# A change to a kernel

A Trainium2 kernel in Tile for eight cores. Each change is traced through the code before it is run; then its result is given, and at the end why.

## The inputs

From the reference program:

~~~python
D_MODEL = 1024
BATCH = 1
SEQ = 256
DEPTH = 2
GRID_W = 64
CTX_LEN = 256
N_MOD = 9
D_FF = 2816
NA_HEADS = 8
NA_HEAD_DIM = 64
NA_WIDTH = NA_HEADS * NA_HEAD_DIM
NA_KH = 8
NA_KW = 16
POOL_WINDOWS = (2, 4, 8, 16)
POOL_GROUPS = len(POOL_WINDOWS)
POOL_WIDTH = D_MODEL - NA_WIDTH
POOL_GROUP_DIM = POOL_WIDTH // POOL_GROUPS
EVEN_IN_WIDTH = 3 * NA_WIDTH + POOL_WIDTH
EVEN_MIX_WIDTH = NA_WIDTH + POOL_WIDTH
CONV_WIDTH = D_MODEL
CONV_K = 3
N_EVEN = (DEPTH + 1) // 2
N_ODD = DEPTH // 2
RMS_EPS = 1e-6
NEG_INF = -1e30
kernel_name = "hybrid_natten_pool_shortconv_dit"
_drawn_inputs = setup_float32
def setup_float32(seed: int = 0) -> dict:
    key = jax.random.key(0)
    ks = jax.random.split(key, 18)
    D = D_MODEL
    def nrm(k, shape, s):
        return jax.random.normal(k, shape, jnp.float32) * s
    return {
        "x": nrm(ks[0], (BATCH, SEQ, D), 1.0),
        "c": nrm(ks[1], (BATCH, D), 1.0),
        "ctx": nrm(ks[2], (BATCH, CTX_LEN, D), 1.0),
        "c_ctx": nrm(ks[3], (D,), 1.0),
        "mod_w": nrm(ks[4], (DEPTH, D, N_MOD * D), 0.5 * D ** -0.5),
        "mod_b": nrm(ks[5], (DEPTH, N_MOD * D), 0.01),
        "norm_g": 1.0 + nrm(ks[6], (DEPTH, 3, D), 0.02),
        "ffn_w13": nrm(ks[7], (DEPTH, 2, D, 2 * D_FF), D ** -0.5),
        "ffn_w2": nrm(ks[8], (DEPTH, 2, D_FF, D), D_FF ** -0.5),
        "even_w_in": nrm(ks[9], (N_EVEN, D, EVEN_IN_WIDTH), D ** -0.5),
        "even_w_out": nrm(ks[10], (N_EVEN, EVEN_MIX_WIDTH, D), EVEN_MIX_WIDTH ** -0.5),
        "na_rpb": nrm(ks[11], (N_EVEN, NA_HEADS, 2 * NA_KH - 1, 2 * NA_KW - 1), 0.1),
        "pool_w": nrm(ks[12], (N_EVEN, POOL_GROUPS, POOL_GROUP_DIM, POOL_GROUP_DIM), POOL_GROUP_DIM ** -0.5),
        "pool_scale": 1.0 + nrm(ks[13], (N_EVEN, POOL_WIDTH), 0.1),
        "conv_w_in": nrm(ks[14], (N_ODD, D, 3 * CONV_WIDTH), D ** -0.5),
        "conv_w": nrm(ks[15], (N_ODD, CONV_K, CONV_WIDTH), CONV_K ** -0.5),
        "conv_w_out": nrm(ks[16], (N_ODD, CONV_WIDTH, D), CONV_WIDTH ** -0.5),
        "final_g": 1.0 + nrm(ks[17], (D,), 0.02),
    }
def setup_float32(seed=0):
    import zlib
    import numpy as np
    out = dict(_drawn_inputs(seed))
    spreads = {}
    factors = {'mod_b': 3.06, 'norm_g': 3.816, 'na_rpb': 8.0, 'final_g': 2.892}
    for name, (base, spread) in spreads.items():
        noise = np.random.default_rng([zlib.crc32(name.encode()), seed]).standard_normal(out[name].shape)
        drawn = base * np.exp(spread * noise) if base else spread * noise
        out[name] = jnp.asarray(drawn.astype(out[name].dtype))
    for name, factor in factors.items():
        out[name] = (out[name] * factor).astype(out[name].dtype)
    return out
def setup_inputs():
    return {k: jnp.asarray(v).astype(jnp.bfloat16) for k, v in setup_float32(0).items()}
~~~

## The kernel

This version passes the check below.

~~~python
import numpy as np
import ml_dtypes
from concourse import bass, mybir
BF = mybir.dt.bfloat16
F32 = mybir.dt.float32
FP = mybir.dt.float16
I32 = mybir.dt.int32
ACT = mybir.ActivationFunctionType
ALU = mybir.AluOpType
AX = mybir.AxisListType
ALL = ("core_a", "core_b", "hbm")
EPS = 1e-6
NEG = -1e30
HID = 352
MW = [128, 128, 96]
def input_shard_spec():
    return {
        "ffn_w2": (None, None, ALL, None),
        "na_rpb": (None, ALL, None, None),
        "pool_w": (None, ("core_a", "core_b"), "hbm", None),
        "pool_scale": (None, ("core_a", "core_b")),
        "conv_w": (None, None, ALL),
        "conv_w_out": (None, ALL, None),
    }
def _consts():
    ident = np.eye(128, dtype=np.float32)
    anti = ident[::-1]
    sel = np.zeros((128, 16), np.float32)
    sel[np.arange(128), np.arange(128) % 16] = 1.0
    c = np.arange(64)
    start = np.clip(c - 8, 0, 48)
    ok = (c[None, :] >= start[:, None]) & (c[None, :] < start[:, None] + 16)
    m = np.where(ok, 0.0, NEG).astype(np.float32)
    mask = np.zeros((128, 4, 64), np.float32)
    for p in range(128):
        mask[p] = m[63 - (p % 64)][None]
    a = np.zeros((4, 256, 256), np.float32)
    t = np.arange(256)
    for g, w in enumerate((2, 4, 8, 16)):
        lo = np.clip(t - w // 2, 0, 256)
        hi = np.clip(t - w // 2 + w, 0, 256)
        for i in range(256):
            a[g, lo[i]:hi[i], i] = 1.0 / (hi[i] - lo[i])
            a[g, i, i] -= 1.0
    base = np.concatenate([ident, anti, sel, mask.reshape(128, 256)], axis=1)
    return base.astype(ml_dtypes.bfloat16), a.astype(ml_dtypes.bfloat16)
def kernel(tc, ins, outs):
    nc = tc.nc
    out = outs[0]
    V, S, G, T, Q = nc.vector, nc.scalar, nc.gpsimd, nc.tensor, nc.sync
    pid = Q.partition_id()
    base_np, pool_np = _consts()
    base_c = nc.inline_tensor(base_np, name="base_const")
    pool_c = nc.inline_tensor(pool_np, name="pool_const")
    scr = nc.dram_tensor("rpb_scratch", [7, 128], BF)
    with (
        tc.sbuf_pool(name="wp", bufs=1) as wp,
        tc.sbuf_pool(name="mwp", bufs=2) as mwp,
        tc.sbuf_pool(name="cm", bufs=1) as cm,
        tc.sbuf_pool(name="wk", bufs=2) as wk,
        tc.psum_pool(name="ps", bufs=1) as pp,
    ):
        rcv = [cm.tile([128, 1024], BF, name=f"rcv{i}") for i in range(8)]
        hnb = [cm.tile([128, 8, 8, 16], FP, name=f"hn{i}") for i in range(10)]
        mdr = [cm.tile([128, 24, 2], F32, name=f"mdr{i}") for i in range(6)]
        fin = [cm.tile([128, 1024], BF, name=f"fin{i}") for i in range(2)]
        shared = [t[:] for t in rcv + hnb + mdr + fin]
        groups = [list(range(8))]
        with tc.collective(replica_groups=groups, shared_outs=shared, sems=38) as cc:
            nsem = [0]
            def bcast(dst, src, **kw):
                sem = cc.sems[nsem[0]]
                nsem[0] += 1
                inc = cc.remote_dma_broadcast_einops(dst, src, remote_sem=sem, **kw)
                cc.wait_inc(sem, inc, acquire=[dst])
            def psum(tag, shape, dt=F32):
                return pp.tile(shape, dt, name="ps_" + tag, tag=tag)
            rowsA = wk.tile([16, 128], BF, name="rowsA", bufs=1)
            Q.dma_start(out=rowsA[0:8, :], in_=ins["c"][0].rearrange("(k p) -> k p", p=128))
            S.dma_start(out=rowsA[8:16, :], in_=ins["c_ctx"][:].rearrange("(k p) -> k p", p=128))
            base = cm.tile([128, 528], BF, name="base")
            G.dma_start(out=base[:], in_=base_c[:])
            ident, anti, sel, maskc = base[:, 0:128], base[:, 128:256], base[:, 256:272], base[:, 272:528]
            identh = cm.tile([128, 128], FP, name="identh")
            V.tensor_copy(identh[:], ident)
            mwt = {}
            def load_mw(l, g, after=None):
                t = mwp.tile([128, 8, 384], BF, name="mw", tag="mw")
                v = ins["mod_w"][l].rearrange("(k p) n -> p k n", p=128)
                Q.dma_start(out=t[:], in_=v[:, :, bass.ds(pid * 384 + 3072 * g, 384)])
                mwt[l, g] = t
            load_mw(0, 0)
            xin = wk.tile([64, 1024], BF, name="xin", bufs=1)
            for c4 in range(4):
                src = ins["x"] if c4 < 2 else ins["ctx"]
                Q.dma_start(out=xin[16 * c4:16 * c4 + 16, :],
                            in_=src[0, bass.ds(pid * 16 + 128 * (c4 % 2), 16), :])
            rowsB = wk.tile([128, 128], BF, name="rowsB", bufs=1)
            S.dma_start(out=rowsB[0:72, :], in_=ins["mod_b"][0].rearrange("(k p) -> k p", p=128))
            S.dma_start(out=rowsB[72:120, :], in_=ins["norm_g"].rearrange("l g (k p) -> (l g k) p", p=128))
            S.dma_start(out=rowsB[120:128, :], in_=ins["final_g"][:].rearrange("(k p) -> k p", p=128))
            rowsC = wk.tile([76, 128], BF, name="rowsC", bufs=1)
            S.dma_start(out=rowsC[0:72, :], in_=ins["mod_b"][1].rearrange("(k p) -> k p", p=128))
            S.dma_start(out=rowsC[72:75, :], in_=ins["conv_w"][0])
            S.dma_start(out=rowsC[75:76, :], in_=ins["pool_scale"][:, :])
            w13t, w2t = {}, {}
            def load_ffn(l, i):
                t = wp.tile([128, 8, 2 * HID], BF, name=f"w13_{l}{i}")
                v = ins["ffn_w13"][l, i].rearrange("(k p) n -> p k n", p=128)
                Q.dma_start(out=t[:, :, 0:HID], in_=v[:, :, bass.ds(pid * HID, HID)])
                Q.dma_start(out=t[:, :, HID:2 * HID], in_=v[:, :, bass.ds(pid * HID + 2816, HID)])
                u = wp.tile([128, 3, 1024], BF, name=f"w2_{l}{i}")
                w = ins["ffn_w2"][l, i]
                Q.dma_start(out=u[:, 0:2, :], in_=w[0:256].rearrange("(j p) n -> p j n", p=128))
                Q.dma_start(out=u[0:96, 2, :], in_=w[256:352])
                w13t[l, i], w2t[l, i] = t, u
            ones = cm.tile([128, 128], BF, name="ones")
            V.memset(ones[:], 1.0 / 1024.0)
            pA = psum("m", [128, 16], BF)
            T.transpose(pA[:], rowsA[:], ident[0:16, 0:16])
            scf = cm.tile([128, 8, 2], F32, name="scf")
            S.activation(scf[:].rearrange("p k s -> p s k"), pA[:].rearrange("p (s k) -> p s k", s=2), ACT.Silu)
            sc = cm.tile([128, 8, 2, 2], BF, name="sc")
            V.tensor_copy(sc[:, :, 0, :], scf[:])
            V.tensor_tensor(sc[:, :, 1, :], scf[:], sc[:, :, 0, :], ALU.subtract)
            pB = psum("m", [128, 128], BF)
            T.transpose(pB[:], rowsB[:], ident)
            colB = cm.tile([128, 128], F32, name="colB")
            V.tensor_copy(colB[:], pB[:])
            pC = psum("m", [128, 76], BF)
            T.transpose(pC[:], rowsC[:], ident[0:76, 0:76])
            colC = cm.tile([128, 76], F32, name="colC")
            V.tensor_copy(colC[:], pC[:])
            gcol = lambda l, i: colB[:, 72 + (l * 3 + i) * 8:72 + (l * 3 + i) * 8 + 8]
            fg = colB[:, 120:128]
            md = {}
            def mods(l, g):
                t = mwt[l, g]
                pm = psum("m", [128, 3, 2, 2])
                for j in range(3):
                    for k in range(8):
                        T.matmul(pm[:, j], lhsT=t[:, k, j * 128:(j + 1) * 128], rhs=sc[:, k],
                                 start=k == 0, stop=k == 7)
                pay = wk.tile([128, 3, 2], F32, name="mpay", tag="mpay")
                V.tensor_copy(pay[:], pm[:, :, 0, :])
                V.tensor_tensor(pay[:], pay[:], pm[:, :, 1, :], ALU.add)
                i = l * 3 + g
                bcast(mdr[i][:], pay[:], repeat="R p j s -> S p (R j) s")
                m = cm.tile([128, 24, 2], F32, name=f"md{i}")
                bsrc = (colB if l == 0 else colC)[:, 24 * g:24 * g + 24]
                V.tensor_tensor(m[:], mdr[i][:], bsrc.unsqueeze(2).to_broadcast([128, 24, 2]), ALU.add)
                n = 2 if (l == 0 and g < 2) else 1
                gs = cm.tile([128, 2, 8], F32, name=f"gs{i}")
                for s in range(n):
                    V.scalar_tensor_tensor(gs[:, s, :], m[:, 8:16, s], 1.0, gcol(l, g), ALU.add, ALU.mult)
                gt = cm.tile([128, 2, 8], F32, name=f"gt{i}")
                for s in range(n):
                    V.tensor_scalar(gt[:, s, :], m[:, 16:24, s], 1.0 if g == 1 else 0.5, None, ALU.mult)
                md[l, g] = (gs, m, gt)
            def bk(ap):
                return ap.unsqueeze(2).to_broadcast([128, 8, 16])
            def rstd(stat, n):
                v = wk.tile([128, n], F32, name="nv", tag=f"nv{n}")
                V.tensor_scalar(v[:], stat, EPS, None, ALU.add)
                y = wk.tile([128, n], F32, name="ny", tag=f"ny{n}")
                V.tensor_scalar(y[:].bitcast(I32), v[:].bitcast(I32), -0.5, 1597463007.0, ALU.mult, ALU.add)
                for _ in range(2):
                    a = wk.tile([128, n], F32, name="na", tag=f"na{n}")
                    V.tensor_tensor(a[:], y[:], y[:], ALU.mult)
                    b = wk.tile([128, n], F32, name="nb", tag=f"nb{n}")
                    V.scalar_tensor_tensor(b[:], a[:], -0.5, v[:], ALU.mult, ALU.mult)
                    y2 = wk.tile([128, n], F32, name="ny", tag=f"ny{n}")
                    V.scalar_tensor_tensor(y2[:], b[:], 1.5, y[:], ALU.add, ALU.mult)
                    y = y2
                return y
            nh = [0]
            def send_hn(z):
                i = nh[0] % 10
                nh[0] += 1
                bcast(hnb[i][:], z, repeat="R p k t -> S p R k t")
                return hnb[i]
            def norm_send(xn, s, lg):
                sq = wk.tile([128, 8, 16], BF, name="sq", tag="sq")
                S.activation(sq[:], xn, ACT.Square)
                st = psum("st", [128, 16])
                for k in range(8):
                    T.matmul(st[:], lhsT=ones[:], rhs=sq[:, k, :], start=k == 0, stop=k == 7)
                gs, m, _ = md[lg]
                xg = wk.tile([128, 8, 16], F32, name="xg", tag="xg")
                V.tensor_tensor(xg[:], xn, bk(gs[:, s, :]), ALU.mult)
                r = rstd(st[:], 16)
                xr = wk.tile([128, 8, 16], F32, name="xr", tag="xr")
                V.tensor_tensor(xr[:], xg[:], r[:].unsqueeze(1).to_broadcast([128, 8, 16]), ALU.mult)
                z = wk.tile([128, 8, 16], FP, name="z", tag="z", bufs=4)
                V.tensor_tensor(z[:], xr[:], bk(m[:, 0:8, s]), ALU.add)
                return send_hn(z[:])
            nr = [0]
            def a2a(ysb):
                i = nr[0] % 8
                nr[0] += 1
                bcast(rcv[i][:], ysb, rearrange="R (S t) d -> S (R t) d")
                return rcv[i]
            def residual(x_old, r, gate, name):
                ps = psum("s", [128, 8, 16])
                for k in range(8):
                    T.matmul(ps[:, k, :], lhsT=r[:, k * 128:(k + 1) * 128], rhs=sel, start=True, stop=True)
                t1 = wk.tile([128, 8, 16], F32, name="t1", tag="t1")
                V.tensor_tensor(t1[:], ps[:], bk(gate), ALU.mult)
                xn = cm.tile([128, 8, 16], F32, name=name)
                V.tensor_tensor(xn[:], t1[:], x_old, ALU.add)
                return xn
            def evict_y(y0, y1):
                ysb = wk.tile([128, 1024], BF, name="ysb", tag="ysb", bufs=3)
                S.copy(ysb[:, 0:512], y0[:])
                V.tensor_copy(ysb[:, 512:1024], y1[:])
                return a2a(ysb[:])
            def ffn(hn, l, i):
                w13, w2 = w13t[l, i], w2t[l, i]
                hs = []
                for m in range(3):
                    mp = MW[m]
                    ps = psum(f"ab{m}", [128, 2, 128])
                    for ab in range(2):
                        for k in range(8):
                            T.matmul(ps[0:mp, ab, :], lhsT=w13[:, k, ab * HID + m * 128:ab * HID + m * 128 + mp],
                                     rhs=hn[:, :, k, :], start=k == 0, stop=k == 7)
                    sa = wk.tile([128, 128], F32, name="sa", tag=f"sa{m}")
                    S.activation(sa[0:mp, :], ps[0:mp, 0, :], ACT.Silu)
                    h = wk.tile([128, 128], BF, name="h", tag=f"h{m}")
                    V.tensor_tensor(h[0:mp, :], sa[0:mp, :], ps[0:mp, 1, :], ALU.mult)
                    hs.append(h)
                ys = []
                for n in range(2):
                    y = psum(f"y{n}", [128, 512])
                    for m in range(3):
                        mp = MW[m]
                        T.matmul(y[:], lhsT=hs[m][0:mp, :], rhs=w2[0:mp, m, n * 512:(n + 1) * 512],
                                 start=m == 0, stop=m == 2)
                    ys.append(y)
                return evict_y(*ys)
            mods(0, 0)
            load_ffn(0, 0)
            pX = psum("y0", [128, 8, 64], BF)
            for k in range(8):
                T.transpose(pX[:, k, :], xin[:, k * 128:(k + 1) * 128], ident[0:64, 0:64])
            xr4 = cm.tile([128, 4, 8, 16], F32, name="xr4")
            V.tensor_copy(xr4[:].rearrange("p c k t -> p k c t"), pX[:].rearrange("p k (c t) -> p k c t", c=4))
            sq4 = wk.tile([128, 4, 8, 16], BF, name="sq4", bufs=1)
            S.activation(sq4[:], xr4[:], ACT.Square)
            st4 = psum("st", [128, 64])
            for k in range(8):
                T.matmul(st4[:], lhsT=ones[:], rhs=sq4[:, :, k, :], start=k == 0, stop=k == 7)
            r4 = rstd(st4[:], 64)
            xn4 = wk.tile([128, 4, 8, 16], F32, name="xn4", bufs=1)
            V.tensor_tensor(xn4[:], xr4[:],
                            r4[:].rearrange("p (c t) -> p c t", c=4).unsqueeze(2).to_broadcast([128, 4, 8, 16]),
                            ALU.mult)
            hn0 = [None] * 4
            gs, m, _ = md[0, 0]
            for c4 in (2, 3, 0, 1):
                s = c4 // 2
                xg = wk.tile([128, 8, 16], F32, name="xg", tag="xg")
                V.tensor_tensor(xg[:], xn4[:, c4], bk(gs[:, s, :]), ALU.mult)
                z = wk.tile([128, 8, 16], FP, name="z", tag="z", bufs=4)
                V.tensor_tensor(z[:], xg[:], bk(m[:, 0:8, s]), ALU.add)
                hn0[c4] = send_hn(z[:])
            xres = [xr4[:, c4] for c4 in range(4)]
            load_mw(0, 1)
            ev = ins["even_w_in"][0].rearrange("(k p) n -> p k n", p=128)
            wqu = wp.tile([128, 8, 128], BF, name="wqu")
            wkv = wp.tile([128, 8, 128], BF, name="wkv")
            Q.dma_start(out=wkv[:, :, 0:64], in_=ev[:, :, bass.ds(pid * 64 + 512, 64)])
            Q.dma_start(out=wkv[:, :, 64:128], in_=ev[:, :, bass.ds(pid * 64 + 1024, 64)])
            Q.dma_start(out=wqu[:, :, 0:64], in_=ev[:, :, bass.ds(pid * 64, 64)])
            Q.dma_start(out=wqu[:, :, 64:128], in_=ev[:, :, bass.ds(pid * 64 + 1536, 64)])
            wcomb = wp.tile([128, 1024], BF, name="wcomb")
            Q.dma_start(out=wcomb[0:64, :], in_=ins["even_w_out"][0, bass.ds(pid * 64, 64), :])
            wop = wp.tile([128, 1024], BF, name="wop")
            pq = Q.snap(pid // 2)
            Q.dma_start(out=wop[:], in_=ins["even_w_out"][0, bass.ds(pq * 128 + 512, 128), :])
            pmat = wp.tile([128, 2, 256], BF, name="pmat")
            Q.dma_start(out=pmat[:], in_=pool_c[bass.ds(pq, 1), :, :].rearrange("o (j p) n -> p (o j) n", p=128))
            pw = wp.tile([64, 128], BF, name="pw")
            Q.dma_start(out=pw[:], in_=ins["pool_w"][0, 0])
            rrow = wk.tile([7, 128], BF, name="rrow", bufs=1)
            V.memset(rrow[:], 0.0)
            Q.dma_start(out=rrow[:, 48:79], in_=ins["na_rpb"][0, 0, 4:11, :])
            Q.dma_start(out=scr[:, :], in_=rrow[:])
            braw = wk.tile([128, 2, 4, 64], BF, name="braw", bufs=1)
            for i in range(2):
                for r2 in range(2):
                    Q.dma_start(out=braw[64 * r2:64 * r2 + 64, i],
                                in_=bass.AP(scr, (2 - 2 * i + r2) * 128, [[1, 64], [128, 4], [1, 64]]))
            bias = cm.tile([128, 2, 256], BF, name="bias")
            for i in range(2):
                V.tensor_tensor(bias[:, i, :], braw[:, i].rearrange("p a b -> p (a b)"), maskc, ALU.add)
            got = [None] * 4
            hn1 = [None] * 4
            order = (2, 3, 0, 1)
            for c4 in order:
                got[c4] = ffn(hn0[c4], 0, 0)
                if c4 == 2:
                    mods(0, 1)
                    pP = psum("m", [128, 64], BF)
                    T.transpose(pP[:], pw[:], ident[0:64, 0:64])
                    pwT = wk.tile([128, 64], BF, name="pwT", bufs=1)
                    V.tensor_scalar(pwT[:], pP[:], colC[:, 75:76], None, ALU.mult)
                    for n in range(2):
                        pW = psum("m", [128, 512])
                        T.matmul(pW[64:128, :], lhsT=pwT[:], rhs=wop[:, n * 512:(n + 1) * 512], start=True, stop=True)
                        S.copy(wcomb[64:128, n * 512:(n + 1) * 512], pW[64:128, :])
                s = c4 // 2
                xn = residual(xres[c4], got[c4], md[0, 0][2][:, s, :], f"x1_{c4}")
                xres[c4] = xn[:]
                hn1[c4] = norm_send(xn[:], s, (0, 1))
            load_mw(0, 2)
            load_ffn(0, 1)
            kvc = cm.tile([128, 2, 128], FP, name="kvc")
            pkc = psum("ab2", [128, 2, 128])
            for c in range(2):
                for k in range(8):
                    T.matmul(pkc[:, c, :], lhsT=wkv[:, k, :], rhs=hn1[2 + c][:, :, k, :], start=k == 0, stop=k == 7)
            S.copy(kvc[:], pkc[:])
            kv = cm.tile([128, 2, 128], FP, name="kv")
            qu = cm.tile([128, 2, 128], FP, name="qu")
            pk = psum("ab0", [128, 2, 128])
            pqu = psum("ab1", [128, 2, 128])
            for c in range(2):
                for k in range(8):
                    T.matmul(pk[:, c, :], lhsT=wkv[:, k, :], rhs=hn1[c][:, :, k, :], start=k == 0, stop=k == 7)
                for k in range(8):
                    T.matmul(pqu[:, c, :], lhsT=wqu[:, k, :], rhs=hn1[c][:, :, k, :], start=k == 0, stop=k == 7)
            S.copy(kv[:], pk[:])
            V.tensor_scalar(qu[0:64], pqu[0:64], 0.125, None, ALU.mult)
            V.tensor_copy(qu[64:128], pqu[64:128])
            pv = psum("m", [128, 4, 128], FP)
            for j in range(4):
                T.transpose(pv[:, j, :], (kv if j < 2 else kvc)[:, j % 2, :], identh[:])
            vt = cm.tile([128, 4, 64], FP, name="vt")
            V.tensor_copy(vt[:], pv[:, :, 64:128])
            pu = psum("st", [128, 2, 128], FP)
            for j in range(2):
                T.transpose(pu[:, j, :], qu[:, j, :], identh[:])
            ut = cm.tile([128, 2, 64], FP, name="ut")
            V.tensor_copy(ut[:], pu[:, :, 64:128])
            mix = cm.tile([128, 256], BF, name="mix")
            pd = psum("s", [128, 256])
            for j in range(2):
                T.matmul(pd[64:128, :], lhsT=ut[:, j, :], rhs=pmat[:, j, :], start=j == 0, stop=j == 1)
            S.copy(mix[64:128, :], pd[64:128, :])
            rc2 = [None, None]
            for i in range(2):
                sp = psum(f"y{i}", [128, 512])
                T.matmul(sp[:, 0:256], lhsT=qu[0:64, i, :], rhs=kv[0:64].rearrange("p c t -> p (c t)"),
                         start=True, stop=False)
                T.matmul(sp[:, 0:256], lhsT=anti, rhs=bias[:, i, :], start=False, stop=True)
                T.matmul(sp[:, 256:512], lhsT=qu[0:64, i, :], rhs=kvc[0:64].rearrange("p c t -> p (c t)"),
                         start=True, stop=True)
                nm = wk.tile([128, 1], F32, name="nm", tag="nm")
                V.reduce_max(nm[:], sp[:], AX.X, negate=True)
                pe = wk.tile([128, 512], F32, name="pe", tag="pe")
                sm = wk.tile([128, 1], F32, name="sm", tag="sm")
                S.activation(pe[:], sp[:], ACT.Exp, bias=nm[:], scale=1.0, accum_out=sm[:])
                rs = wk.tile([128, 1], F32, name="rs", tag="rs")
                V.reciprocal(rs[:], sm[:])
                pn = wk.tile([128, 512], BF, name="pn", tag="pn")
                V.tensor_scalar(pn[:], pe[:], rs[:], None, ALU.mult)
                pt = psum("m", [128, 4, 128], BF)
                for j in range(4):
                    T.transpose(pt[:, j, :], pn[:, j * 128:(j + 1) * 128], ident)
                pts = wk.tile([128, 4, 128], BF, name="pts", tag="pts")
                V.tensor_copy(pts[:], pt[:])
                po = psum("st", [128, 128])
                for j in range(4):
                    T.matmul(po[0:64, :], lhsT=vt[:, j, :], rhs=pts[:, j, :], start=j == 0, stop=j == 3)
                S.copy(mix[0:64, i * 128:(i + 1) * 128], po[0:64, :])
                ys = []
                for n in range(2):
                    y = psum(f"ab{n}", [128, 512])
                    T.matmul(y[:], lhsT=mix[:, i * 128:(i + 1) * 128], rhs=wcomb[:, n * 512:(n + 1) * 512],
                             start=True, stop=True)
                    ys.append(y)
                rc2[i] = evict_y(*ys)
            mods(0, 2)
            hn2 = [None, None]
            for c in range(2):
                xn = residual(xres[c], rc2[c], md[0, 1][2][:, 0, :], f"x2_{c}")
                xres[c] = xn[:]
                hn2[c] = norm_send(xn[:], 0, (0, 2))
            load_mw(1, 0)
            load_ffn(1, 0)
            load_mw(1, 1)
            wcv = wp.tile([128, 8, 3, 128], BF, name="wcv")
            cv = ins["conv_w_in"][0].rearrange("(k p) n -> p k n", p=128)
            for j in range(3):
                Q.dma_start(out=wcv[:, :, j, :], in_=cv[:, :, bass.ds(pid * 128 + 1024 * j, 128)])
            wco = wp.tile([128, 1024], BF, name="wco")
            Q.dma_start(out=wco[:], in_=ins["conv_w_out"][0])
            load_mw(1, 2)
            load_ffn(1, 1)
            def ffn_stage(hn, l, i, gate_lg, next_lg, tag):
                nxt = [None, None]
                for c in range(2):
                    r = ffn(hn[c], l, i)
                    xn = residual(xres[c], r, md[gate_lg][2][:, 0, :], f"{tag}_{c}")
                    xres[c] = xn[:]
                    if next_lg is not None:
                        nxt[c] = norm_send(xn[:], 0, next_lg)
                return nxt
            mods(1, 0)
            hn3 = ffn_stage(hn2, 0, 1, (0, 2), (1, 0), "x3")
            mods(1, 1)
            hn4 = ffn_stage(hn3, 1, 0, (1, 0), (1, 1), "x4")
            mods(1, 2)
            zp = cm.tile([128, 258], F32, name="zp")
            V.memset(zp[:, 0:1], 0.0)
            V.memset(zp[:, 257:258], 0.0)
            pj = [psum(f"ab{j}", [128, 2, 128]) for j in range(3)]
            cgs = cm.tile([128, 2, 128], F32, name="cgs")
            for c in range(2):
                for j in (1, 2, 0):
                    for k in range(8):
                        T.matmul(pj[j][:, c, :], lhsT=wcv[:, k, j, :], rhs=hn4[c][:, :, k, :],
                                 start=k == 0, stop=k == 7)
                S.copy(cgs[:, c], pj[1][:, c])
                V.tensor_tensor(zp[:, 1 + 128 * c:129 + 128 * c], cgs[:, c], pj[2][:, c], ALU.mult)
            hn5 = [None, None]
            rc5 = [None, None]
            for c in range(2):
                a = wk.tile([128, 128], F32, name="ca", tag="ca")
                V.tensor_scalar(a[:], zp[:, 128 * c:128 * c + 128], colC[:, 72:73], None, ALU.mult)
                b = wk.tile([128, 128], F32, name="cb", tag="cb")
                V.scalar_tensor_tensor(b[:], zp[:, 128 * c + 1:128 * c + 129], colC[:, 73:74], a[:], ALU.mult, ALU.add)
                d = wk.tile([128, 128], F32, name="cd", tag="cd")
                V.scalar_tensor_tensor(d[:], zp[:, 128 * c + 2:128 * c + 130], colC[:, 74:75], b[:], ALU.mult, ALU.add)
                e = wk.tile([128, 128], BF, name="ce", tag="ce")
                V.tensor_tensor(e[:], d[:], pj[0][:, c], ALU.mult)
                ys = []
                for n in range(2):
                    y = psum(f"y{n}", [128, 512])
                    T.matmul(y[:], lhsT=e[:], rhs=wco[:, n * 512:(n + 1) * 512], start=True, stop=True)
                    ys.append(y)
                rc5[c] = evict_y(*ys)
            for c in range(2):
                xn = residual(xres[c], rc5[c], md[1, 1][2][:, 0, :], f"x5_{c}")
                xres[c] = xn[:]
                hn5[c] = norm_send(xn[:], 0, (1, 2))
            for c in range(2):
                r = ffn(hn5[c], 1, 1)
                xn = residual(xres[c], r, md[1, 2][2][:, 0, :], f"x6_{c}")
                sq = wk.tile([128, 8, 16], BF, name="sq", tag="sq")
                S.activation(sq[:], xn[:], ACT.Square)
                st = psum("st", [128, 16])
                for k in range(8):
                    T.matmul(st[:], lhsT=ones[:], rhs=sq[:, k, :], start=k == 0, stop=k == 7)
                xg = wk.tile([128, 8, 16], F32, name="xg", tag="xg")
                V.tensor_tensor(xg[:], xn[:], bk(fg), ALU.mult)
                rr = rstd(st[:], 16)
                z = wk.tile([128, 8, 16], BF, name="zo", tag="zo")
                V.tensor_tensor(z[:], xg[:], rr[:].unsqueeze(1).to_broadcast([128, 8, 16]), ALU.mult)
                pf = psum("m", [16, 8, 128], BF)
                for k in range(8):
                    T.transpose(pf[:, k, :], z[:, k, :], ident)
                pay = wk.tile([16, 1024], BF, name="fpay", tag="fpay")
                V.tensor_copy(pay[:], pf[:].rearrange("t k p -> t (k p)"))
                bcast(fin[c][:], pay[:], repeat="R t d -> S (R t) d")
                Q.dma_start(out=out[0, 128 * c:128 * c + 128, :], in_=fin[c][:])
~~~

## The check

Each version is built for the chip and then run in the instruction-level simulator with its race detector on. The run must end, and the outputs must be finite and agree with the reference within bounds. A version can fail by a data race, a semaphore race, a deadlock, NaN or inf, wrong values, a read of memory that it has not written, or a refusal by the build. The simulator fills memory that was never written with NaN and refuses most reads of bytes that still belong to an earlier tile. Tile gives a tile its slot at its first write; tiles of one tag take their slots in the order in which the code first writes them, while other ready work may be reordered; a deadlock over slots is found when the kernel is built. The race detector takes semaphore waits and drains, with what follows from them, as order. Queue order serves between TensorE's matmuls and transposes, except in the row-tile case below; on another engine it does not order a compute instruction's write after an earlier compute instruction's read, whatever the distance. It also counts as data races, when nothing orders them, two engines on one PSUM bank and 32-partition quadrant, reads included; two matmuls from different row tiles of one tiling mode into one bank and quadrant; and two Pool instructions in which different Q7 cores both read or both write the same 16 partitions, the cores being counted from each operand's start partition. A wait on an engine's compute instruction covers its earlier compute instructions. Most reads of SBUF or PSUM bytes last written under another tensor's name are refused, padding included.

## Change 1, to the kernel above

~~~diff
--- before.py
+++ after.py
@@ -83,12 +83,21 @@
             ident, anti, sel, maskc = base[:, 0:128], base[:, 128:256], base[:, 256:272], base[:, 272:528]
             identh = cm.tile([128, 128], FP, name="identh")
             V.tensor_copy(identh[:], ident)
+            pend = []
+            def gate(inst, n=1):
+                for _ in range(n):
+                    if pend:
+                        for d in pend.pop(0)():
+                            tc.add_manual_dep(
+                                d.ins, inst.ins.name,
+                                mybir.DependencyInfo(mybir.DependencyClass.Sync, mybir.DependencyReason.DATA),
+                                reason="load window")
             mwt = {}
             def load_mw(l, g, after=None):
                 t = mwp.tile([128, 8, 384], BF, name="mw", tag="mw")
                 v = ins["mod_w"][l].rearrange("(k p) n -> p k n", p=128)
-                Q.dma_start(out=t[:], in_=v[:, :, bass.ds(pid * 384 + 3072 * g, 384)])
                 mwt[l, g] = t
+                return [Q.dma_start(out=t[:], in_=v[:, :, bass.ds(pid * 384 + 3072 * g, 384)])]
             load_mw(0, 0)
             xin = wk.tile([64, 1024], BF, name="xin", bufs=1)
             for c4 in range(4):
@@ -107,13 +116,15 @@
             def load_ffn(l, i):
                 t = wp.tile([128, 8, 2 * HID], BF, name=f"w13_{l}{i}")
                 v = ins["ffn_w13"][l, i].rearrange("(k p) n -> p k n", p=128)
-                Q.dma_start(out=t[:, :, 0:HID], in_=v[:, :, bass.ds(pid * HID, HID)])
-                Q.dma_start(out=t[:, :, HID:2 * HID], in_=v[:, :, bass.ds(pid * HID + 2816, HID)])
                 u = wp.tile([128, 3, 1024], BF, name=f"w2_{l}{i}")
                 w = ins["ffn_w2"][l, i]
-                Q.dma_start(out=u[:, 0:2, :], in_=w[0:256].rearrange("(j p) n -> p j n", p=128))
-                Q.dma_start(out=u[0:96, 2, :], in_=w[256:352])
                 w13t[l, i], w2t[l, i] = t, u
+                return [
+                    lambda: [Q.dma_start(out=t[:, :, 0:HID], in_=v[:, :, bass.ds(pid * HID, HID)])],
+                    lambda: [Q.dma_start(out=t[:, :, HID:2 * HID], in_=v[:, :, bass.ds(pid * HID + 2816, HID)])],
+                    lambda: [Q.dma_start(out=u[:, 0:2, :], in_=w[0:256].rearrange("(j p) n -> p j n", p=128)),
+                             Q.dma_start(out=u[0:96, 2, :], in_=w[256:352])],
+                ]
             ones = cm.tile([128, 128], BF, name="ones")
             V.memset(ones[:], 1.0 / 1024.0)
             pA = psum("m", [128, 16], BF)
@@ -134,7 +145,7 @@
             gcol = lambda l, i: colB[:, 72 + (l * 3 + i) * 8:72 + (l * 3 + i) * 8 + 8]
             fg = colB[:, 120:128]
             md = {}
-            def mods(l, g):
+            def mods(l, g, ngate=0):
                 t = mwt[l, g]
                 pm = psum("m", [128, 3, 2, 2])
                 for j in range(3):
@@ -143,7 +154,8 @@
                                  start=k == 0, stop=k == 7)
                 pay = wk.tile([128, 3, 2], F32, name="mpay", tag="mpay")
                 V.tensor_copy(pay[:], pm[:, :, 0, :])
-                V.tensor_tensor(pay[:], pay[:], pm[:, :, 1, :], ALU.add)
+                pay_i = V.tensor_tensor(pay[:], pay[:], pm[:, :, 1, :], ALU.add)
+                gate(pay_i, ngate)
                 i = l * 3 + g
                 bcast(mdr[i][:], pay[:], repeat="R p j s -> S p (R j) s")
                 m = cm.tile([128, 24, 2], F32, name=f"md{i}")
@@ -179,7 +191,7 @@
                 nh[0] += 1
                 bcast(hnb[i][:], z, repeat="R p k t -> S p R k t")
                 return hnb[i]
-            def norm_send(xn, s, lg):
+            def norm_send(xn, s, lg, ng=0):
                 sq = wk.tile([128, 8, 16], BF, name="sq", tag="sq")
                 S.activation(sq[:], xn, ACT.Square)
                 st = psum("st", [128, 16])
@@ -192,7 +204,8 @@
                 xr = wk.tile([128, 8, 16], F32, name="xr", tag="xr")
                 V.tensor_tensor(xr[:], xg[:], r[:].unsqueeze(1).to_broadcast([128, 8, 16]), ALU.mult)
                 z = wk.tile([128, 8, 16], FP, name="z", tag="z", bufs=4)
-                V.tensor_tensor(z[:], xr[:], bk(m[:, 0:8, s]), ALU.add)
+                zi = V.tensor_tensor(z[:], xr[:], bk(m[:, 0:8, s]), ALU.add)
+                gate(zi, ng)
                 return send_hn(z[:])
             nr = [0]
             def a2a(ysb):
@@ -209,12 +222,13 @@
                 xn = cm.tile([128, 8, 16], F32, name=name)
                 V.tensor_tensor(xn[:], t1[:], x_old, ALU.add)
                 return xn
-            def evict_y(y0, y1):
+            def evict_y(y0, y1, n=1):
                 ysb = wk.tile([128, 1024], BF, name="ysb", tag="ysb", bufs=3)
                 S.copy(ysb[:, 0:512], y0[:])
-                V.tensor_copy(ysb[:, 512:1024], y1[:])
+                e = V.tensor_copy(ysb[:, 512:1024], y1[:])
+                gate(e, n)
                 return a2a(ysb[:])
-            def ffn(hn, l, i):
+            def ffn(hn, l, i, early=0):
                 w13, w2 = w13t[l, i], w2t[l, i]
                 hs = []
                 for m in range(3):
@@ -225,7 +239,9 @@
                             T.matmul(ps[0:mp, ab, :], lhsT=w13[:, k, ab * HID + m * 128:ab * HID + m * 128 + mp],
                                      rhs=hn[:, :, k, :], start=k == 0, stop=k == 7)
                     sa = wk.tile([128, 128], F32, name="sa", tag=f"sa{m}")
-                    S.activation(sa[0:mp, :], ps[0:mp, 0, :], ACT.Silu)
+                    si = S.activation(sa[0:mp, :], ps[0:mp, 0, :], ACT.Silu)
+                    if m == 0:
+                        gate(si, early)
                     h = wk.tile([128, 128], BF, name="h", tag=f"h{m}")
                     V.tensor_tensor(h[0:mp, :], sa[0:mp, :], ps[0:mp, 1, :], ALU.mult)
                     hs.append(h)
@@ -238,8 +254,9 @@
                                  start=m == 0, stop=m == 2)
                     ys.append(y)
                 return evict_y(*ys)
-            mods(0, 0)
-            load_ffn(0, 0)
+            pend += load_ffn(0, 0)
+            pend.pop(0)()
+            mods(0, 0, 1)
             pX = psum("y0", [128, 8, 64], BF)
             for k in range(8):
                 T.transpose(pX[:, k, :], xin[:, k * 128:(k + 1) * 128], ident[0:64, 0:64])
@@ -262,43 +279,61 @@
                 xg = wk.tile([128, 8, 16], F32, name="xg", tag="xg")
                 V.tensor_tensor(xg[:], xn4[:, c4], bk(gs[:, s, :]), ALU.mult)
                 z = wk.tile([128, 8, 16], FP, name="z", tag="z", bufs=4)
-                V.tensor_tensor(z[:], xg[:], bk(m[:, 0:8, s]), ALU.add)
+                zi = V.tensor_tensor(z[:], xg[:], bk(m[:, 0:8, s]), ALU.add)
+                if c4 == 2:
+                    gate(zi)
                 hn0[c4] = send_hn(z[:])
             xres = [xr4[:, c4] for c4 in range(4)]
-            load_mw(0, 1)
             ev = ins["even_w_in"][0].rearrange("(k p) n -> p k n", p=128)
             wqu = wp.tile([128, 8, 128], BF, name="wqu")
             wkv = wp.tile([128, 8, 128], BF, name="wkv")
-            Q.dma_start(out=wkv[:, :, 0:64], in_=ev[:, :, bass.ds(pid * 64 + 512, 64)])
-            Q.dma_start(out=wkv[:, :, 64:128], in_=ev[:, :, bass.ds(pid * 64 + 1024, 64)])
-            Q.dma_start(out=wqu[:, :, 0:64], in_=ev[:, :, bass.ds(pid * 64, 64)])
-            Q.dma_start(out=wqu[:, :, 64:128], in_=ev[:, :, bass.ds(pid * 64 + 1536, 64)])
             wcomb = wp.tile([128, 1024], BF, name="wcomb")
-            Q.dma_start(out=wcomb[0:64, :], in_=ins["even_w_out"][0, bass.ds(pid * 64, 64), :])
             wop = wp.tile([128, 1024], BF, name="wop")
             pq = Q.snap(pid // 2)
-            Q.dma_start(out=wop[:], in_=ins["even_w_out"][0, bass.ds(pq * 128 + 512, 128), :])
             pmat = wp.tile([128, 2, 256], BF, name="pmat")
-            Q.dma_start(out=pmat[:], in_=pool_c[bass.ds(pq, 1), :, :].rearrange("o (j p) n -> p (o j) n", p=128))
             pw = wp.tile([64, 128], BF, name="pw")
-            Q.dma_start(out=pw[:], in_=ins["pool_w"][0, 0])
+            bias = cm.tile([128, 2, 256], BF, name="bias")
+            def load_even():
+                return [
+                    Q.dma_start(out=wkv[:, :, 0:64], in_=ev[:, :, bass.ds(pid * 64 + 512, 64)]),
+                    Q.dma_start(out=wkv[:, :, 64:128], in_=ev[:, :, bass.ds(pid * 64 + 1024, 64)]),
+                    Q.dma_start(out=wqu[:, :, 0:64], in_=ev[:, :, bass.ds(pid * 64, 64)]),
+                    Q.dma_start(out=wqu[:, :, 64:128], in_=ev[:, :, bass.ds(pid * 64 + 1536, 64)]),
+                ]
+            def load_eout():
+                return [
+                    Q.dma_start(out=pw[:], in_=ins["pool_w"][0, 0]),
+                    Q.dma_start(out=wop[:], in_=ins["even_w_out"][0, bass.ds(pq * 128 + 512, 128), :]),
+                    Q.dma_start(out=wcomb[0:64, :], in_=ins["even_w_out"][0, bass.ds(pid * 64, 64), :]),
+                    Q.dma_start(out=pmat[:],
+                                in_=pool_c[bass.ds(pq, 1), :, :].rearrange("o (j p) n -> p (o j) n", p=128)),
+                ]
             rrow = wk.tile([7, 128], BF, name="rrow", bufs=1)
             V.memset(rrow[:], 0.0)
-            Q.dma_start(out=rrow[:, 48:79], in_=ins["na_rpb"][0, 0, 4:11, :])
-            Q.dma_start(out=scr[:, :], in_=rrow[:])
+            S.dma_start(out=rrow[:, 48:79], in_=ins["na_rpb"][0, 0, 4:11, :])
+            S.dma_start(out=scr[:, :], in_=rrow[:])
             braw = wk.tile([128, 2, 4, 64], BF, name="braw", bufs=1)
             for i in range(2):
                 for r2 in range(2):
-                    Q.dma_start(out=braw[64 * r2:64 * r2 + 64, i],
+                    S.dma_start(out=braw[64 * r2:64 * r2 + 64, i],
                                 in_=bass.AP(scr, (2 - 2 * i + r2) * 128, [[1, 64], [128, 4], [1, 64]]))
-            bias = cm.tile([128, 2, 256], BF, name="bias")
             for i in range(2):
                 V.tensor_tensor(bias[:, i, :], braw[:, i].rearrange("p a b -> p (a b)"), maskc, ALU.add)
+            wcv = wp.tile([128, 8, 3, 128], BF, name="wcv")
+            cv = ins["conv_w_in"][0].rearrange("(k p) n -> p k n", p=128)
+            wco = wp.tile([128, 1024], BF, name="wco")
+            def load_cv(j):
+                return [Q.dma_start(out=wcv[:, :, j, :], in_=cv[:, :, bass.ds(pid * 128 + 1024 * j, 128)])]
+            pend += [lambda: load_mw(0, 1), load_even, load_eout, lambda: load_mw(0, 2)]
+            pend += load_ffn(0, 1) + [lambda: load_mw(1, 0)] + load_ffn(1, 0) + [lambda: load_mw(1, 1)]
+            pend += [lambda: load_cv(1), lambda: load_cv(2), lambda: load_cv(0), lambda: load_mw(1, 2),
+                     lambda: [Q.dma_start(out=wco[:], in_=ins["conv_w_out"][0])]]
+            pend += load_ffn(1, 1)
             got = [None] * 4
             hn1 = [None] * 4
             order = (2, 3, 0, 1)
             for c4 in order:
-                got[c4] = ffn(hn0[c4], 0, 0)
+                got[c4] = ffn(hn0[c4], 0, 0, 1 if c4 == 2 else 0)
                 if c4 == 2:
                     mods(0, 1)
                     pP = psum("m", [128, 64], BF)
@@ -312,9 +347,7 @@
                 s = c4 // 2
                 xn = residual(xres[c4], got[c4], md[0, 0][2][:, s, :], f"x1_{c4}")
                 xres[c4] = xn[:]
-                hn1[c4] = norm_send(xn[:], s, (0, 1))
-            load_mw(0, 2)
-            load_ffn(0, 1)
+                hn1[c4] = norm_send(xn[:], s, (0, 1), int(c4 == 1))
             kvc = cm.tile([128, 2, 128], FP, name="kvc")
             pkc = psum("ab2", [128, 2, 128])
             for c in range(2):
@@ -330,7 +363,8 @@
                     T.matmul(pk[:, c, :], lhsT=wkv[:, k, :], rhs=hn1[c][:, :, k, :], start=k == 0, stop=k == 7)
                 for k in range(8):
                     T.matmul(pqu[:, c, :], lhsT=wqu[:, k, :], rhs=hn1[c][:, :, k, :], start=k == 0, stop=k == 7)
-            S.copy(kv[:], pk[:])
+            ki = S.copy(kv[:], pk[:])
+            gate(ki, 1)
             V.tensor_scalar(qu[0:64], pqu[0:64], 0.125, None, ALU.mult)
             V.tensor_copy(qu[64:128], pqu[64:128])
             pv = psum("m", [128, 4, 128], FP)
@@ -386,32 +420,20 @@
             for c in range(2):
                 xn = residual(xres[c], rc2[c], md[0, 1][2][:, 0, :], f"x2_{c}")
                 xres[c] = xn[:]
-                hn2[c] = norm_send(xn[:], 0, (0, 2))
-            load_mw(1, 0)
-            load_ffn(1, 0)
-            load_mw(1, 1)
-            wcv = wp.tile([128, 8, 3, 128], BF, name="wcv")
-            cv = ins["conv_w_in"][0].rearrange("(k p) n -> p k n", p=128)
-            for j in range(3):
-                Q.dma_start(out=wcv[:, :, j, :], in_=cv[:, :, bass.ds(pid * 128 + 1024 * j, 128)])
-            wco = wp.tile([128, 1024], BF, name="wco")
-            Q.dma_start(out=wco[:], in_=ins["conv_w_out"][0])
-            load_mw(1, 2)
-            load_ffn(1, 1)
-            def ffn_stage(hn, l, i, gate_lg, next_lg, tag):
+                hn2[c] = norm_send(xn[:], 0, (0, 2), c)
+            def ffn_stage(hn, l, i, gate_lg, next_lg, tag, early):
                 nxt = [None, None]
                 for c in range(2):
-                    r = ffn(hn[c], l, i)
+                    r = ffn(hn[c], l, i, early if c == 0 else 0)
+                    if c == 0:
+                        mods(*next_lg)
                     xn = residual(xres[c], r, md[gate_lg][2][:, 0, :], f"{tag}_{c}")
                     xres[c] = xn[:]
                     if next_lg is not None:
-                        nxt[c] = norm_send(xn[:], 0, next_lg)
+                        nxt[c] = norm_send(xn[:], 0, next_lg, c)
                 return nxt
-            mods(1, 0)
-            hn3 = ffn_stage(hn2, 0, 1, (0, 2), (1, 0), "x3")
-            mods(1, 1)
-            hn4 = ffn_stage(hn3, 1, 0, (1, 0), (1, 1), "x4")
-            mods(1, 2)
+            hn3 = ffn_stage(hn2, 0, 1, (0, 2), (1, 0), "x3", 0)
+            hn4 = ffn_stage(hn3, 1, 0, (1, 0), (1, 1), "x4", 1)
             zp = cm.tile([128, 258], F32, name="zp")
             V.memset(zp[:, 0:1], 0.0)
             V.memset(zp[:, 257:258], 0.0)
@@ -422,7 +444,8 @@
                     for k in range(8):
                         T.matmul(pj[j][:, c, :], lhsT=wcv[:, k, j, :], rhs=hn4[c][:, :, k, :],
                                  start=k == 0, stop=k == 7)
-                S.copy(cgs[:, c], pj[1][:, c])
+                ci = S.copy(cgs[:, c], pj[1][:, c])
+                gate(ci, 1 - c)
                 V.tensor_tensor(zp[:, 1 + 128 * c:129 + 128 * c], cgs[:, c], pj[2][:, c], ALU.mult)
             hn5 = [None, None]
             rc5 = [None, None]
@@ -441,6 +464,7 @@
                     T.matmul(y[:], lhsT=e[:], rhs=wco[:, n * 512:(n + 1) * 512], start=True, stop=True)
                     ys.append(y)
                 rc5[c] = evict_y(*ys)
+            mods(1, 2)
             for c in range(2):
                 xn = residual(xres[c], rc5[c], md[1, 1][2][:, 0, :], f"x5_{c}")
                 xres[c] = xn[:]
~~~

### Trace

Step 1. The hunks, in order.
- `pend`/`gate`: a Python list of load closures. Each `gate` pops and runs up to n of them and attaches each DMA to the given instruction by a Sync manual dependency.
- `load_mw`: same DMA into tag "mw" (bufs=2), now returned.
- `load_ffn`: allocates `t` and `u` and returns three closures; it issues nothing itself.
- `mods`, `norm_send`, `evict_y`, `ffn`: optional gates on `pay_i`, `zi`, `e`, `si`; `evict_y` defaults to n=1.
- Start: first closure run by hand, then `mods(0, 0, 1)`.
- hn0 loop: one gate at c4 == 2.
- Even weights: the `wkv`, `wqu`, `pw`, `wop`, `wcomb`, `pmat` loads move into `load_even` and `load_eout`. The rpb chain moves from Q to S. `wcv`, `wco` are allocated earlier. `pend` is filled.
- First FFN loop: early gate at c4 == 2, norm gate at c4 == 1; the eager `load_mw(0, 2)` and `load_ffn(0, 1)` go.
- `ki`, hn2, `ffn_stage`, `ci`: more gates. `mods(1,0)` and `mods(1,1)` move inside `ffn_stage`; `mods(1,2)` moves behind the conv eviction.

Step 2. Do the closures capture the right variables? Each `load_ffn` call has its own `t, v, u, w`, which nothing rebinds. `load_even` reads `ev`, `wkv`, `wqu`; `load_cv(j)` takes its index as an argument. `pid` and `pq` are Q values and every closure that uses them issues on Q. The loads moved to S use no `pid`. Binding is sound.

Step 3. Which way does the edge run? The call passes `d.ins` first and `inst.ins.name` second. The DMA is traced after `inst`, so the useful reading is that the DMA waits on `inst`. The other reading would make an earlier instruction wait on a later one. The text of `add_manual_dep` is not printed; the purpose "load window" fits the first reading, and the verdict need not rest on it.

Step 4. The start, by hand. `pend += load_ffn(0, 0)` gives three items: w13 first half, w13 second half, w2 pair. `pend.pop(0)()` issues the first. `mods(0, 0, 1)` reaches `gate(pay_i, ngate)` and issues the second. In the hn0 loop, c4 = 2 comes first and `gate(zi)` issues the third. `pend` is now empty, and `w13_00` and `w2_00` are written in program order before the first `ffn`.

Step 5. The refill, numbered: 1 mw(0,1); 2 `load_even`; 3 `load_eout`; 4 mw(0,2); 5-7 ffn(0,1); 8 mw(1,0); 9-11 ffn(1,0); 12 mw(1,1); 13 cv1; 14 cv2; 15 cv0; 16 mw(1,2); 17 wco; 18-20 ffn(1,1). That is 20 items.

Step 6. First trip, c4 = 2. `ffn(hn0[2], 0, 0, 1)`: at m = 0, `gate(si, early)` runs item 1. At the end `evict_y(*ys)` with n=1 runs item 2. Back in the loop, `mods(0, 1)` reads `mwt[0, 1]`, which item 1 has set; its ngate is 0, so it pops nothing.

The next lines are `T.transpose(pP[:], pw[:], ident[0:64, 0:64])` and, twice, `T.matmul(pW[64:128, :], lhsT=pwT[:], rhs=wop[:, n * 512:(n + 1) * 512], ...)`. Who has written `pw` and `wop`? Their only writers are in `load_eout`, which is item 3. Five closures have run so far (three of ffn(0,0), then items 1 and 2); item 3 is not among them.

Step 7. Could another gate stand between? `gate(zi)` ran while `pend` held only the w2 pair, and later trips of that loop are skipped by `if c4 == 2`. `residual` has no gate. `norm_send` of c4 = 2 comes after the pool block and passes `int(c4 == 1)` = 0. Nothing closes the gap. Item 3 runs at c4 = 3, in `evict_y`. Before the change the same loads stood ahead of the loop.

Step 8. Can the scheduler mend the order? Tile takes its dependencies from the access history as traced. The transpose of `pw` is traced with no writer; the later DMA becomes a write after a read, so it must wait for that read. Reordering therefore cannot put the DMA first. `pw` takes its slot at the first write, so the read is of a tile that holds nothing: unwritten bytes, whether refused at the access or met as NaN. `wop` is alike. If NaN were let through, `pwT`, `pW` and `wcomb[64:128]` would carry it into the mix product.

Step 9. The remaining pops. c4=3: item 3. c4=0: 4. c4=1: 5, then norm 6. `ki`: 7. Attention evictions: 8, 9. `mods(0, 2)` needs item 4, present. hn2 c=1: 10. Stage x3: eviction c=0: 11; `mods(1,0)` needs 8, present; c=1: 12, norm 13. Stage x4: early 14; eviction 15; `mods(1,1)` needs 12, present; c=1: 16, norm 17. Conv reads `wcv` after 13-15. `ci` at c=0: 18; rc5 evictions: 19, 20, with `wco` already from 17. `mods(1,2)` needs 16, present. ffn(1,1) reads after 20. All 20 are used in time but item 3, whose `pmat`, and `wcomb[0:64]`, are read only later.

Step 10. Tag "mw" with two slots: mw(0,2) takes the slot of (0,0), whose matmuls are long past. mw(1,0) takes that of (0,1), read at c4 = 2. mw(1,1) takes that of (0,2); item 12 is traced after `mods(0,2)`. mw(1,2) follows `mods(1,0)`. No slot waits on a later reader.

Step 11. The rpb chain on S: `rrow` memset, DMA in, DMA to `scr`, four reads of `scr`. The Trainium skill says one queue does not order a DMA that reads what an earlier DMA wrote; a completion wait is needed. Tile must supply it from the access history of `scr`, as it had to on Q. The rows read run from 0 to 6 of 7, unchanged. The printed lines show no new exposure here.

Step 12. The moved `mods` calls. `mods(1,0)` at c == 0 comes before `norm_send(..., (1, 0), 0)`, and `md[1, 2]` exists before its `norm_send`. Both calls of `ffn_stage` pass a tuple, so `mods(*next_lg)` is legal. Semaphores are still taken one per broadcast, and the number of broadcasts is the same.

Step 13. Weighing. One fault is found, and it holds on every schedule: the pool block at c4 = 2 reads `pw`, then `wop`, one gate before `load_eout` runs. The forecast is a failure by a read of memory never written, met first at the transpose of `pw`. A refusal during the build over a tile with no slot, or NaN, is the lesser possibility.

Verdict before the run: it reads memory that it has not written, or goes out of bounds (chance of passing: 4 in 100).

### Result

The version produced NaN or inf.

~~~text
concourse.bass_interp.WorkerFailure: Worker process crashed during simulation: 1 (exit code 1), 2 (exit code 1), 3 (exit code 1), 4 (exit code 1), 5 (exit code 1), 6 (exit code 1), 7 (exit code 1), 8 (exit code 1)
Worker 1 raised bass_rust.NonfiniteError: ps_m_433 has 8192 nan elements, 100%
(The other workers' errors are in this exception's `raised`, and on stderr.)
~~~

## Trying a fix

Step 6 found it: `ps_m_433`'s 8192 NaN elements are 128 x 64, the shape of `pP`, all of it transposed from unwritten `pw`. `load_eout` must run before the pool block; exchanging it with `load_even`, read only after the loop, supplies that without moving another gate.

~~~diff
--- before.py
+++ after.py
@@ -325,5 +325,5 @@
             def load_cv(j):
                 return [Q.dma_start(out=wcv[:, :, j, :], in_=cv[:, :, bass.ds(pid * 128 + 1024 * j, 128)])]
-            pend += [lambda: load_mw(0, 1), load_even, load_eout, lambda: load_mw(0, 2)]
+            pend += [lambda: load_mw(0, 1), load_eout, load_even, lambda: load_mw(0, 2)]
             pend += load_ffn(0, 1) + [lambda: load_mw(1, 0)] + load_ffn(1, 0) + [lambda: load_mw(1, 1)]
             pend += [lambda: load_cv(1), lambda: load_cv(2), lambda: load_cv(0), lambda: load_mw(1, 2),
~~~

The eviction gate of c4 = 2 now writes `pw`, `wop`, `wcomb[0:64]` and `pmat` before the pool block is traced. `load_even` runs at c4 = 3, ahead of the first read of `wkv`. All 20 pops keep their places and no tile grows. The loads wait on an eviction that needs none of them, so no cycle appears. The remaining risk is a race that the NaN hid in the moved `mods` calls or the manual edges. Chance of passing: 90 in 100.

The patched version passed the check.

The pass bears out step 6: with `load_eout` second in `pend`, the NaN is gone and nothing hidden behind it showed; the patched version was not run on a chip. The patch cures the fault. It gives up one gate of lead: the `wkv` and `wqu` loads now issue at c4 = 3. By the code, `mods(0, 1, 1)` would also run `load_eout` in time, untried. No run tested the other hunks alone.

## Why change 1 failed

The deciding rule is that Tile draws its dependencies from the accesses as traced: a read traced before its writer gets no dependency on it. In the passing kernel the loads of `pw` and `wop` stood ahead of the loop.

A chip would be harmed too (not run): the transpose takes leftover SBUF bytes as `pw`, and `pwT` and `pW` carry them through `wcomb[64:128]` into the output projection of the even block, so the code gives wrong results, NaN or not.

The trace in hindsight. The cause was reached, but the forecast form, a read refused as unwritten, was not what came. Steps 6 and 7 decided it. Step 13's "is the lesser possibility" is false as to NaN: NaN was what the run reported first. Step 8 had allowed both, "refused at the access or met as NaN". The pop counts recount correctly: 20 items, the last two in the rc5 evictions. Step 3 rests on a direction of the edge that the printed lines do not spell out; the patched version carries the same gates, so under the simulator the doubt causes no failure. Step 11 saw no new exposure in the S chain, and the patched version, which keeps that chain, passed; that holds for the simulator only. No second fault was named, and none showed.

To carry over. When eager loads are turned into a queue of closures popped by gates, count the pops up to each first reader and check that the closure which writes its tile has already run in program order.
